# A change to a kernel

A Trainium2 kernel in Tile. Each change is traced through the code before it is run; then its result is given, and at the end why.

## The inputs

From the reference program:

~~~python
D_MODEL = 2048
BATCH = 1
SEQ = 256
DEPTH = 2
N_MIXERS = 2
N_HEADS = 16
HEAD_DIM = D_MODEL // N_HEADS
ROT_DIM = HEAD_DIM // 4
ROPE_THETA = 500000.0
EPS = 1e-6
A_KV_HEADS = 4
IDX_HEADS = 16
IDX_DIM = 64
IDX_ROT_DIM = IDX_DIM // 4
IDX_TOPK_MAX = 256
A_QBLOCK = 128
A_IN = N_HEADS * HEAD_DIM + 2 * A_KV_HEADS * HEAD_DIM + IDX_HEADS * IDX_DIM + IDX_DIM + IDX_HEADS
MOBA_BLOCK = 256
MOBA_TOPK = 3
B_QBLOCK = 32
B_IN = 3 * N_HEADS * HEAD_DIM
D_FF = -(-8 * D_MODEL // (3 * 256)) * 256
N_A = (DEPTH + 1) // 2
N_B = DEPTH // 2
kernel_name = "hybrid_dsa_moba_sandwich_adaln"
_drawn_inputs = setup_inputs
def setup_inputs(seed: int = 0) -> dict:
    key = jax.random.key(seed)
    ks = jax.random.split(key, 13)
    f32 = jnp.float32
    hd = N_HEADS * HEAD_DIM
    x = jax.random.normal(ks[0], (BATCH, SEQ, D_MODEL), f32)
    c = jax.random.normal(ks[1], (BATCH, D_MODEL), f32)
    start = jax.random.randint(ks[2], (BATCH, 1), 0, 4096, dtype=jnp.int32)
    positions = start + jnp.arange(SEQ, dtype=jnp.int32)[None, :]
    a_w_in = jax.random.normal(ks[3], (N_A, D_MODEL, A_IN), f32) * D_MODEL ** -0.5
    a_w_o = jax.random.normal(ks[4], (N_A, hd, D_MODEL), f32) * hd ** -0.5
    b_w_in = jax.random.normal(ks[5], (N_B, D_MODEL, B_IN), f32) * D_MODEL ** -0.5
    b_w_o = jax.random.normal(ks[6], (N_B, hd, D_MODEL), f32) * hd ** -0.5
    ada_w = jax.random.normal(ks[7], (DEPTH, D_MODEL, 6 * D_MODEL), f32) * (0.5 * D_MODEL ** -0.5)
    ada_b = jax.random.normal(ks[8], (DEPTH, 6 * D_MODEL), f32) * 0.01
    norm_g = 1.0 + 0.02 * jax.random.normal(ks[9], (DEPTH, 4, D_MODEL), f32)
    ffn_w_in = jax.random.normal(ks[10], (DEPTH, D_MODEL, 2 * D_FF), f32) * D_MODEL ** -0.5
    ffn_w_out = jax.random.normal(ks[11], (DEPTH, D_FF, D_MODEL), f32) * D_FF ** -0.5
    return {"x": x, "c": c, "positions": positions,
            "a_w_in": a_w_in, "a_w_o": a_w_o, "b_w_in": b_w_in, "b_w_o": b_w_o,
            "ada_w": ada_w, "ada_b": ada_b, "norm_g": norm_g,
            "ffn_w_in": ffn_w_in, "ffn_w_out": ffn_w_out}
def setup_inputs(seed=0):
    import zlib
    import numpy as np
    out = dict(_drawn_inputs(seed))
    spreads = {}
    factors = {}
    for name, (base, spread) in spreads.items():
        noise = np.random.default_rng([zlib.crc32(name.encode()), seed]).standard_normal(out[name].shape)
        drawn = base * np.exp(spread * noise) if base else spread * noise
        out[name] = __import__('jax').numpy.asarray(drawn.astype(out[name].dtype))
    for name, factor in factors.items():
        out[name] = (out[name] * factor).astype(out[name].dtype)
    return out
~~~

## The kernel

This version passes the check below.

~~~python
from contextlib import ExitStack
import numpy as np
import concourse.bass as bass
import concourse.tile as tile
from concourse import mybir
F32 = mybir.dt.float32
F32R = mybir.dt.float32r
I32 = mybir.dt.int32
AF = mybir.ActivationFunctionType
ALU = mybir.AluOpType
AX = mybir.AxisListType
D = 2048
S = 256
P = 128
KT = D // P
DEPTH = 2
N_HEADS = 16
HD = 128
ROT = 32
KV = 4
IH = 16
ID = 64
IROT = 16
TOPK = 64
DFF = 5632
FT = DFF // P
CUTS = (0, 8, 15, 22)
EPS = 1e-6
APART = 4
WARM = 10
THETA = 500000.0
QSCALE = float(HD ** -0.5)
ISCALE = float(IH ** -0.5 * ID ** -0.5)
NEG = -3.0e38
RS = 9.0 / 64.0
GONE = -3.4e38
TWO_PI_HI = 6.28125
TWO_PI_MID = float(np.float32(2 * np.pi - 6.28125).view(np.uint32).__and__(np.uint32(0xFFFFE000)).view(np.float32))
TWO_PI_LO = float(np.float32(2 * np.pi - 6.28125 - TWO_PI_MID))
INV_2PI = float(np.float32(1.0 / (2 * np.pi)))
ROUND_MAGIC = 12582912.0
PI_SAFE = 3.1415925
def trunk(ctx, tc, xT, xn, c, c_cols, pos, consts, mod_b, gains, ada, ada_rows, a_small, a_in, a_o, b_in, b_o, f_in, f_out, out):
    nc = tc.nc
    V, A, T, G = nc.vector, nc.scalar, nc.tensor, nc.gpsimd
    one = ctx.enter_context(tc.tile_pool(name="one", bufs=1))
    blk = ctx.enter_context(tc.tile_pool(name="blk", bufs=20))
    wp = ctx.enter_context(tc.tile_pool(name="wp", bufs=4))
    tmp = ctx.enter_context(tc.tile_pool(name="tmp", bufs=4))
    sm = ctx.enter_context(tc.tile_pool(name="sm", bufs=3))
    psum = ctx.enter_context(tc.tile_pool(name="psum", bufs=5, space=bass.MemoryType.PSUM))
    dram = ctx.enter_context(tc.tile_pool(name="dram", bufs=1, space=bass.MemoryType.DRAM))
    psum_a = ctx.enter_context(tc.tile_pool(name="psum_a", bufs=3, space=bass.MemoryType.PSUM))
    def big(dt=F32, shape=(P, 2, 512)):
        return blk.tile(list(shape), dt, tag="blk", name="blk")
    def t2(shape=(P, 2, 256), dt=F32):
        return tmp.tile(list(shape), dt, tag="t2", name="t2")
    def t1(w=S):
        return tmp.tile([P, w], F32, tag="t1", bufs=8, name="t1")
    def soft(shape):
        return tmp.tile(shape, F32, tag="soft", bufs=3, name="soft")
    def bank():
        return psum_a.tile([P, 512], F32, tag="bank", name="bank")
    def acc():
        return psum.tile([P, 512], F32, tag="acc", name="acc")
    c_b = one.tile([P, D], F32, name="c_b")
    c_row = wp.tile([P, D], F32, tag="ada", bufs=2, name="ada")
    nc.sync.dma_start(c_row[0:1, :], c)
    ones_m = one.tile([P, P], F32, name="ones_m")
    V.memset(ones_m, 1.0 / D)
    x_tile = one.tile([P, KT * S], F32, name="x")
    x = x_tile.rearrange("p (k s) -> p k s", k=KT)
    x_tok = x_tile.rearrange("p (t d) -> p t d", t=2)
    for j in range(0, KT, 4):
        nc.sync.dma_start(x[:, j:j + 4, :], xT[:, j:j + 4, :])
    for i in range(4):
        cb = acc()
        T.matmul(cb, ones_m[0:1, :], c_row[0:1, 512 * i:512 * i + 512], start=True, stop=True)
        A.activation(c_b[:, 512 * i:512 * i + 512], cb, AF.Silu, scale=float(D))
    modraw = one.tile([P, DEPTH * 6 * KT], F32, name="modraw")
    modlate = one.tile([P, 2 * KT], F32, name="modlate")
    def small_inputs():
        modb = one.tile([P, DEPTH * 6 * KT], F32, name="modb")
        nc.sync.dma_start(modb, mod_b)
        gain = one.tile([P, DEPTH * 4 * KT], F32, name="gain")
        nc.sync.dma_start(gain, gains)
        cst = one.tile([P, 4], F32, name="cst")
        nc.sync.dma_start(cst, consts)
        c_col = one.tile([P, KT], F32, name="c_col")
        nc.sync.dma_start(c_col, c_cols)
        A.activation(c_col, c_col, AF.Silu)
        return modb, gain, cst, c_col
    jp = t2((P, P))
    G.iota(jp, pattern=[[1, P]], base=0, channel_multiplier=-1, allow_small_or_imprecise_dtypes=True)
    ident = one.tile([P, P], F32, name="ident")
    V.tensor_scalar(ident, jp, 0.0, None, op0=ALU.is_equal)
    scaled_ident = one.tile([P, P], F32, name="scaled_ident")
    V.tensor_scalar(scaled_ident, ident, RS, None, op0=ALU.mult)
    tri1 = one.tile([P, S], F32, name="tri1")
    V.memset(tri1[:, :P], 0.0)
    tri = tri1[:, P:]
    V.tensor_scalar(tri, jp, 0.0, NEG, op0=ALU.is_gt, op1=ALU.mult)
    def rope_tables(col, cos_t, sin_t):
        posi = tmp.tile([P, S], I32, tag="t2", name="posi")
        nc.sync.dma_start(posi, pos.to_broadcast([P, S]))
        ang = t2((P, S))
        V.tensor_copy(ang, posi)
        V.tensor_scalar(ang, ang, cst[:, col:col + 1], None, op0=ALU.mult)
        n = t2((P, S))
        V.tensor_scalar(n, ang, INV_2PI, ROUND_MAGIC, op0=ALU.mult, op1=ALU.add)
        V.tensor_scalar(n, n, ROUND_MAGIC, None, op0=ALU.subtract)
        for part in (TWO_PI_HI, TWO_PI_MID, TWO_PI_LO):
            V.scalar_tensor_tensor(ang, n, -part, ang, op0=ALU.mult, op1=ALU.add)
        V.tensor_scalar(ang, ang, PI_SAFE, -PI_SAFE, op0=ALU.min, op1=ALU.max)
        A.activation(sin_t, ang, AF.Sin)
        A.activation(n, ang, AF.Sin, scale=0.5)
        V.tensor_mul(n, n, n)
        V.tensor_scalar(cos_t, n, -2.0, 1.0, op0=ALU.mult, op1=ALU.add)
        V.tensor_scalar(sin_t, sin_t, cst[:, col + 1:col + 2], None, op0=ALU.mult)
    def mod_col(layer, part, j):
        i = (layer * 6 + part) * KT + j
        return slice(i, i + 1)
    def ada_tile(layer, part, j):
        w = wp.tile([P, D], F32, tag="ada", bufs=2, name="ada")
        nc.sync.dma_start(w, ada[layer, part * KT + j])
        V.scalar_tensor_tensor(w, w, 1.0, c_b, op0=ALU.mult, op1=ALU.mult,
                               accum_out=modraw[:, mod_col(layer, part, j)])
    def ada_halves(part, j):
        for i, sums in enumerate((modraw, modlate)):
            w = big(F32, (P, D // 2))
            nc.sync.dma_start(w, ada[0, part * KT + j, :, i * (D // 2):(i + 1) * (D // 2)])
            V.scalar_tensor_tensor(w, w, 1.0, c_b[:, i * (D // 2):(i + 1) * (D // 2)], op0=ALU.mult, op1=ALU.mult,
                                   accum_out=sums[:, mod_col(0, part, j)])
    row_bank = []
    def ada_row_tile(layer, part, k):
        w = wp.tile([P, D], F32, tag="ada", bufs=2, name="ada")
        nc.sync.dma_start(w, ada_rows[k])
        if k == 0:
            row_bank.append(acc())
        b = row_bank[-1]
        for q in range(4):
            T.matmul(b[32 * q:32 * q + 32, :], c_col[:, k:k + 1].to_broadcast([P, 32]), w[:, 512 * q:512 * q + 512],
                     start=k == 0, stop=k == KT - 1, tile_position=(0, 32 * q))
        if k < KT - 1:
            return
        rows = t2((P, 512))
        A.activation(rows, b, AF.Copy)
        tb = bank()
        for i in range(4):
            T.transpose(tb[:, i * P:(i + 1) * P], rows[:, i * P:(i + 1) * P], ident)
        i = (layer * 6 + part) * KT
        V.tensor_copy(modraw[:, i:i + KT].rearrange("p (q i) -> p q i", q=4),
                      tb.rearrange("p (i q z) -> p q i z", i=4, q=4)[:, :, :, 0])
    class Pace:
        queue = []
        rate = 0.0
        due = 0.0
        ahead = False
    def ada_steps(n):
        for _ in range(min(n, len(Pace.queue))):
            fn, *args = Pace.queue.pop(0)
            fn(*args)
    def pace(parts, rate):
        assert not Pace.queue, len(Pace.queue)
        Pace.queue = [(ada_tile, layer_, p, j) for layer_, p in parts for j in range(KT)]
        Pace.rate, Pace.due = rate, 0.0
    def tick(dma):
        Pace.due += Pace.rate
        while Pace.due >= 1.0 and Pace.queue:
            Pace.due -= 1.0
            with tc.issue_after(dma.ins):
                ada_steps(1)
    def cols(t, layer, part, per):
        i = (layer * per + part) * KT
        return t[:, i:i + KT]
    def scale_cols(layer, part, norm):
        out = sm.tile([P, KT], F32, tag="cols", name="cols", bufs=8)
        V.tensor_add(out, cols(modraw, layer, part, 6), cols(modb, layer, part, 6))
        V.scalar_tensor_tensor(out, out, 1.0, cols(gain, layer, norm, 4), op0=ALU.add, op1=ALU.mult)
        return out
    def shift_cols(layer, part):
        out = sm.tile([P, KT], F32, tag="cols", name="cols", bufs=8)
        V.tensor_add(out, cols(modraw, layer, part, 6), cols(modb, layer, part, 6))
        return out
    def gate_cols(layer, part, norm):
        out = sm.tile([P, KT], F32, tag="cols", name="cols", bufs=8)
        V.tensor_add(out, cols(modraw, layer, part, 6), cols(modb, layer, part, 6))
        V.tensor_mul(out, out, cols(gain, layer, norm, 4))
        return out
    def row_of(col):
        b = bank()
        T.transpose(b[:KT, :P], col, ident)
        sb = sm.tile([KT, P], F32, tag="row", name="row", bufs=1)
        A.activation(sb, b[:KT, :P], AF.Copy, scale=RS)
        d = dram.tile([1, D], F32, tag="row", name="row_d", bufs=2)
        nc.sync.dma_start(d.rearrange("o (k p) -> (o k) p", p=P), sb)
        halves = [big(F32, (P, D // 2)) for _ in range(2)]
        for i, half in enumerate(halves):
            nc.sync.dma_start(half, d[:, i * (D // 2):(i + 1) * (D // 2)].to_broadcast([P, D // 2]))
        return [halves[g // 2][:, 512 * (g % 2):512 * (g % 2) + 512] for g in range(4)]
    def split(dst_hi, dst_lo, src):
        return A.activation(dst_hi, src, AF.Copy), V.tensor_sub(dst_lo, src, dst_hi)
    def load_split(src, kk, width, own=None, after=None):
        raw = wp.tile([P, kk, width], F32, tag="raw", bufs=5, name="raw")
        dma = nc.sync.dma_start(raw, src)
        if own == "blk":
            hi, lo = (big(F32R, (P, kk, width)) for _ in range(2))
        elif own == "ada":
            both = wp.tile([P, 2, kk, width], F32R, tag="ada", bufs=2, name="ada")
            hi, lo = both[:, 0], both[:, 1]
        else:
            hi = wp.tile([P, kk, width], F32R, tag="hi", bufs=4, name="hi")
            lo = wp.tile([P, kk, width], F32R, tag="lo", bufs=4, name="lo")
        if after:
            with tc.issue_after(after[0].ins):
                A.activation(hi, raw, AF.Copy)
            with tc.issue_after(after[1].ins):
                V.tensor_sub(lo, raw, hi)
        elif Pace.ahead:
            with tc.high_priority(offset=100):
                split(hi, lo, raw)
        else:
            split(hi, lo, raw)
        if not own and not after:
            tick(dma)
        return hi, lo
    class Group:
        def __init__(self, srcs, kk, widths, hs, half=False, new=acc, lone=False):
            self.srcs, self.kk, self.widths, self.hs, self.half = srcs, kk, widths, hs, half
            self.lone = lone
            if half and lone:
                self.acc = [new()[:, :S] for _ in widths]
            elif half:
                self.banks = [new() for _ in widths[::2]]
                self.acc = [self.banks[i // 2][:w, (i % 2) * S:(i % 2 + 1) * S] for i, w in enumerate(widths)]
            else:
                self.acc = [new() for _ in widths]
            self.nk = kk * len(srcs)
        def part(self, i, fs, hi, lo):
            def each():
                for f in fs:
                    o = sum(self.widths[:f])
                    for r in range(self.kk):
                        k = i * self.kk + r
                        yield f, self.acc[f], self.widths[f], k, self.hs(k), hi[:, r, o:o + self.widths[f]], lo[:, r, o:o + self.widths[f]]
            def wide(ends):
                for f, a, w, k, h, w_hi, _ in each():
                    if (k == self.nk - 1) == ends:
                        T.matmul(a[:w, :], w_hi, h, start=k == 0, stop=k == self.nk - 1)
            if self.half:
                for f, a, w, k, h, w_hi, w_lo in each():
                    first = k == 0 and (self.lone or f % 2 == 0)
                    T.matmul(a, w_hi, h[:, :S], start=first, stop=False, skip_group_check=True)
                    T.matmul(a, w_hi, h[:, S:], start=False, stop=False, skip_group_check=True)
                for f, a, w, k, h, w_hi, w_lo in each():
                    T.matmul(a, w_lo, h[:, :S], start=False, stop=k == self.nk - 1, skip_group_check=True)
                return
            wide(False)
            for f, a, w, k, h, _, w_lo in each():
                T.matmul(a[:w, S:], w_lo, h[:, :S], start=False, stop=False)
            wide(True)
        def load(self, i, own=None, after=None):
            return load_split(self.srcs[i], self.kk, sum(self.widths), own, after)
        def step(self, i, halves=None):
            hi, lo = halves or self.load(i)
            self.part(i, range(len(self.widths)), hi, lo)
        def run(self, apart=1):
            n = len(self.srcs) - apart
            for i in range(n):
                self.step(i)
            last = [load_split(self.srcs[i], self.kk, sum(self.widths)) for i in range(n, n + apart)]
            for f in range(len(self.widths)):
                for i, (hi, lo) in enumerate(last):
                    self.part(n + i, [f], hi, lo)
            return self
    def evac(dst, g, f, scale=1.0):
        a, w = g.acc[f], g.widths[f]
        if g.half:
            A.activation(dst, a, AF.Copy, scale=scale)
            return
        r = t1()
        A.activation(r[:w], a[:w, S:], AF.Copy, scale=scale)
        if scale == 1.0:
            V.tensor_add(dst, a[:w, :S], r[:w])
        else:
            V.scalar_tensor_tensor(dst, a[:w, :S], scale, r[:w], op0=ALU.mult, op1=ALU.add)
    class TokenGroup:
        def __init__(self, srcs, kk, hs, new=(acc, acc)):
            self.srcs, self.kk, self.hs = srcs, kk, hs
            self.accs = [f() for f in new]
            self.nk = kk * len(srcs)
        def load(self, i, own=None, after=None):
            return load_split(self.srcs[i], self.kk, 512, own, after)
        def part(self, i, ts, hi, lo):
            for t in ts:
                for r in range(self.kk):
                    k = i * self.kk + r
                    h = self.hs(k)
                    for c in (0, S):
                        T.matmul(self.accs[t], h[:, c + t * P:c + (t + 1) * P], hi[:, r, :],
                                 start=k == 0 and c == 0, stop=False)
            for t in ts:
                for r in range(self.kk):
                    k = i * self.kk + r
                    T.matmul(self.accs[t], self.hs(k)[:, t * P:(t + 1) * P], lo[:, r, :],
                             start=False, stop=k == self.nk - 1)
        def step(self, i, halves=None):
            hi, lo = halves or self.load(i)
            self.part(i, range(2), hi, lo)
        def run(self, apart=0, waiting=()):
            n = len(self.srcs) - apart
            for i in range(n):
                self.step(i)
                while i == 1 and waiting:
                    waiting.pop(0)()
            self.left = [(i, *self.load(i)) for i in range(n, len(self.srcs))]
            return self
        def close(self, t):
            for i, hi, lo in self.left:
                self.part(i, [t], hi, lo)
        def warm(self, other, n):
            i, hi, _ = self.left[-1]
            for r in range(n):
                T.matmul(other.accs[0], self.hs(i * self.kk)[:, :P], hi[:, 0, :], start=True, stop=True)
        def out(self):
            v = big()
            for t in range(2):
                A.activation(v[:, t, :], self.accs[t], AF.Copy)
            return v
    def rsqrt_cols(v, n=2):
        y = sm.tile([P, n], F32, tag="ny", name="ny", bufs=5)
        z = sm.tile([P, n], F32, tag="nu", name="nu")
        m = sm.tile([P, n], F32, tag="nm", name="nm")
        V.tensor_scalar(y.bitcast(I32), v.bitcast(I32), -0.5, 1597463007.0, op0=ALU.mult, op1=ALU.add)
        V.tensor_scalar(m, v, RS, None, op0=ALU.mult)
        for w in (v, m):
            for t in range(n):
                c = slice(t, t + 1)
                V.scalar_tensor_tensor(z[:, c], y[:, c], w[:, c], y[:, c], op0=ALU.mult, op1=ALU.mult)
            V.scalar_tensor_tensor(z, z, -10.0 / 3.0, z, op0=ALU.add, op1=ALU.mult)
            end = V.scalar_tensor_tensor(y, z, 5.0, y, op0=ALU.add, op1=ALU.mult)
        return y, end
    def by_token(y):
        rb = bank()
        for t in range(2):
            T.matmul(rb[:, t * P:(t + 1) * P], y[:, t:t + 1].to_broadcast([P, P]), scaled_ident, start=True, stop=True)
        r = tmp.tile([P, S], F32, tag="r", bufs=1, name="r")
        A.activation(r, rb[:, :S], AF.Copy)
        return r
    def pick(ps, i):
        return ps.rearrange("p (t c) -> p t c", t=4)[:, 2 * i:2 * i + 2, 0]
    def sum_rows(ps, i, sq, start=True, stop=True):
        for t in range(2):
            T.matmul(ps[:, (2 * i + t) * P:(2 * i + t + 1) * P], sq[:, t * P:(t + 1) * P], ones_m,
                     start=start and t == 0, stop=stop and t == 1, skip_group_check=True)
    def bc(r, n):
        return r[:, None, :].to_broadcast([P, n, S])
    def x_norm():
        ps = bank()
        for j in range(0, KT, 2):
            sq = t2()
            A.activation(sq, x[:, j:j + 2, :], AF.Square)
            V.tensor_add(sq[:, 0, :], sq[:, 0, :], sq[:, 1, :])
            sum_rows(ps, 0, sq[:, 0, :], j == 0, j == KT - 2)
        v = sm.tile([P, 2], F32, tag="x2", bufs=1, name="x2")
        V.tensor_scalar(v, pick(ps, 0), EPS, None, op0=ALU.add)
        return by_token(rsqrt_cols(v)[0]), v
    class Tail:
        def __init__(self, g_c, x2=None):
            self.row, self.x2, self.y = row_of(g_c), x2, None
            self.st = sm.tile([P, 6, 4], F32, tag="st", name="st", bufs=2)
            self.r1, self.r2 = [None] * 2, [None] * 2
        def take(self, g, grp, ts=(0, 1), kept=None):
            if self.y is None:
                self.y = kept or []
            if len(self.y) == g:
                self.y.append(big())
            for t in ts:
                self.one(g, t, grp.accs[t], kept)
            if g == 2:
                n = 2 if self.x2 is None else 6
                self.three = sm.tile([P, 6], F32, tag="three", name="three", bufs=2)
                V.tensor_reduce(self.three[:, :n], self.st[:, :n, 0:3], axis=AX.X, op=ALU.add)
                V.tensor_scalar(self.three[:, 0:2], self.three[:, 0:2], D * EPS, None, op0=ALU.add)
        def one(self, g, t, y, kept):
            out = self.y[g][:, t, :]
            if kept:
                s = t2((P, 512))
                V.tensor_add(s, y, out)
                y = s
            sums = [self.st[:, 2 * i + t, g:g + 1] for i in range(3)]
            A.activation(t2((P, 512)), y, AF.Square, accum_out=sums[0])
            V.tensor_mul(out, y, self.row[g])
            if self.x2 is not None:
                V.scalar_tensor_tensor(t2((P, 512)), out, 1.0, x_tok[:, t, 512 * g:512 * g + 512], op0=ALU.mult,
                                       op1=ALU.mult, accum_out=sums[1])
                A.activation(t2((P, 512)), out, AF.Square, accum_out=sums[2])
        def total(self, i, t, scale):
            v = sm.tile([P, 1], F32, tag="tot%d" % i, name="tot")
            n = 2 * i + t
            V.tensor_scalar(v, self.st[:, n, 3:4], self.three[:, n:n + 1], scale, op0=ALU.add, op1=ALU.mult)
            return v
        def norms(self, t):
            r1, end = rsqrt_cols(self.total(0, t, 1.0 / D), 1)
            self.r1[t] = r1
            if self.x2 is None:
                return end
            xy, gg = self.total(1, t, 2.0 / D), self.total(2, t, 1.0 / D)
            v = sm.tile([P, 1], F32, tag="nv", name="nv")
            V.scalar_tensor_tensor(v, gg, r1, xy, op0=ALU.mult, op1=ALU.add)
            V.scalar_tensor_tensor(v, v, r1, self.x2[:, t:t + 1], op0=ALU.mult, op1=ALU.add)
            V.tensor_scalar(v, v, EPS, None, op0=ALU.max)
            self.r2[t], end = rsqrt_cols(v, 1)
            return end
        def add_to_x(self, t, f, w):
            xs = x_tok[:, t, f:f + w]
            y = self.y[f // 512][:, t, f % 512:f % 512 + w]
            V.scalar_tensor_tensor(xs, y, self.r1[t], xs, op0=ALU.mult, op1=ALU.add)
            return xs
        def finish(self, grp, kept):
            n = 2
            grp.close(0)
            self.take(3, grp, [0], kept)
            end = self.norms(0)
            grp.close(1)
            sums = [acc() for _ in range(n)]
            for g in range(n):
                T.matmul(sums[g], ident, x_tok[:, 1, 512 * g:512 * g + 512], start=True, stop=False)
            with tc.issue_after(end.ins):
                self.take(3, grp, [1], kept)
                self.norms(1)
            for t in range(2):
                if t:
                    diag = t1()[:, :P]
                    V.tensor_scalar(diag, ident, self.r1[1], None, op0=ALU.mult)
                for g in range(4):
                    xs = x_tok[:, t, 512 * g:512 * g + 512]
                    if t and g < n:
                        T.matmul(sums[g], diag, self.y[g][:, t, :], start=False, stop=True)
                        A.activation(xs, sums[g], AF.Copy)
                    else:
                        self.add_to_x(t, 512 * g, 512)
                    nc.sync.dma_start(out[t * P:(t + 1) * P, 512 * g:512 * g + 512], xs)
    def cross(tail, last, kept, a_c, s_c, groups, squares):
        h = []
        gs = groups(lambda k: h[k // 2][:, k % 2, :])
        halves = [[g.load(jj, own=own) for g in gs] for jj, own in enumerate(("ada", "blk"))]
        a_r = sm.tile([P, KT], F32, tag="cols", name="cols", bufs=8)
        V.tensor_scalar(a_r, a_c, RS, None, op0=ALU.mult)
        scaled = {}
        def unit(jj, t):
            w = 256 if jj < 2 else 512
            if w == 256 or jj % 2 == 0:
                xs = tail.add_to_x(t, 256 * jj, w)
                scaled[t] = t1() if w == 256 else t2((P, 512))
                A.activation(scaled[t], xs, AF.Copy, scale=tail.r2[t])
            b = bank()
            for i in range(2):
                c = P * i + (256 * jj) % w
                T.transpose(b[:, i * P:(i + 1) * P], scaled[t][:, c:c + P], ident)
            if t == 0:
                h.append(big(F32R))
            f = t1().rearrange("p (i s) -> p i s", i=2)
            c, d = (slice(2 * jj + i, 2 * jj + i + 1) for i in range(2))
            V.tensor_scalar(f[:, 0, :], b[:, :P], a_r[:, c], s_c[:, c], op0=ALU.mult, op1=ALU.add)
            A.activation(f[:, 1, :], b[:, P:2 * P], AF.Identity, scale=a_r[:, d], bias=s_c[:, d])
            return split(h[jj][:, :, t * P:(t + 1) * P], h[jj][:, :, S + t * P:S + (t + 1) * P], f)
        def parts(jj, t):
            for g, hl in zip(gs, halves[jj]):
                g.part(jj, [t], *hl)
        last.close(0)
        tail.take(3, last, [0], kept)
        end = tail.norms(0)
        unit(0, 0)
        last.close(1)
        last.warm(gs[0], WARM)
        with tc.issue_after(end.ins):
            tail.take(3, last, [1], kept)
        unit(1, 0)
        parts(0, 0)
        parts(1, 0)
        end = tail.norms(1)
        after = unit(0, 1)
        with tc.issue_after(end.ins):
            unit(1, 1)
        parts(0, 1)
        parts(1, 1)
        for jj in range(2, KT // 2):
            halves.append([g.load(jj, after=after if jj == 2 else None) for g in gs])
            with tc.issue_after(end.ins):
                for t in range(2):
                    unit(jj, t)
            for t in range(2):
                parts(jj, t)
        x2 = None
        if squares:
            sx = sm.tile([P, 2, 4], F32, tag="sx", name="sx", bufs=1)
            for t in range(2):
                for g in range(4):
                    A.activation(t2((P, 512)), x_tok[:, t, 512 * g:512 * g + 512], AF.Square, accum_out=sx[:, t, g:g + 1])
            x2 = sm.tile([P, 2], F32, tag="x2", bufs=1, name="x2")
            V.tensor_reduce(x2, sx, axis=AX.X, op=ALU.add)
            V.tensor_scalar(x2, x2, 1.0 / D, EPS, op0=ALU.mult, op1=ALU.add)
        return h, gs, x2
    SWAP16 = [(i + 16) % 32 for i in range(32)]
    SWAP8 = [(i + 8) % 16 if i < 16 else i for i in range(32)]
    def rope_heads(t):
        q, s, u = t1(), t1(), t1()
        for j in range(4):
            A.activation(q[ROT * j:ROT * (j + 1), :], t[0:ROT, j, :], AF.Copy)
        V.stream_shuffle(out=s, in_=q, mask=SWAP16)
        V.tensor_mul(s, s, sin_q)
        V.tensor_mul(u, q, cos_q)
        V.tensor_add(u, u, s)
        for j in range(4):
            A.activation(t[0:ROT, j, :], u[ROT * j:ROT * (j + 1), :], AF.Copy)
    def rope_index(t, m):
        s = t2()[:, :m, :]
        V.stream_shuffle(out=s, in_=t, mask=SWAP8)
        V.tensor_mul(s, s, bc(sin_i, m))
        u = t2()[:, :m, :]
        V.tensor_mul(u, t, bc(cos_i, m))
        V.tensor_add(t, u, s)
    def attend(q, v, heads, o_tiles, mask0, mask1):
        o_tiles += [big(F32R) for _ in range(2)]
        first = bank()
        for n, (qi, kt, vc, h) in enumerate(heads):
            T.matmul(first[:, n * P:(n + 1) * P], q[:, qi, 0:P], kt[:, 0:P], start=True, stop=True)
        second = []
        for half in range(2):
            b = bank()
            for n in range(2):
                qi, kt, vc, h = heads[2 * half + n]
                T.matmul(b[:, n * S:(n + 1) * S], q[:, qi, P:2 * P], kt, start=True, stop=True)
            second.append(b)
        def softmax(ps, m, width, mask):
            p = soft([P, m, width])
            mx = sm.tile([P, m], F32, tag="mx", name="mx")
            rs = sm.tile([P, m], F32, tag="rs", name="rs")
            for i in range(m):
                V.tensor_tensor_reduce(p[:, i, :], ps[:, i * width:(i + 1) * width], mask, 1.0, NEG, ALU.add, ALU.max,
                                       mx[:, i:i + 1])
            V.tensor_scalar(mx, mx, -1.0, None, op0=ALU.mult)
            for i in range(m):
                A.activation(p[:, i, :], p[:, i, :], AF.Exp, bias=mx[:, i:i + 1], accum_out=rs[:, i:i + 1])
            V.reciprocal(rs, rs)
            for i in range(m):
                A.activation(p[:, i, :], p[:, i, :], AF.Copy, scale=rs[:, i:i + 1])
            return p
        p0 = softmax(first, 4, P, mask0)
        for half in range(2):
            p1 = softmax(second[half], 2, S, mask1)
            for n in range(2):
                qi, kt, vc, h = heads[2 * half + n]
                pt = bank()
                T.transpose(pt[:, 0:P], p0[:, 2 * half + n, :], ident)
                T.transpose(pt[:, P:2 * P], p1[:, n, 0:P], ident)
                T.transpose(pt[:, 2 * P:3 * P], p1[:, n, P:2 * P], ident)
                ps = tmp.tile([P, 3 * P], F32, tag="pT", bufs=2, name="pT")
                A.activation(ps, pt[:, :3 * P], AF.Copy)
                o = bank()
                T.matmul(o[:, 0:S], v[:, 0, vc], ps[:, 0:S], start=True, stop=False)
                T.matmul(o[:, P:S], v[:, 1, vc], ps[:, S:S + P], start=False, stop=True)
                dst = o_tiles[h // 2]
                split(dst[:, h % 2, :S], dst[:, h % 2, S:], o[:, :S])
    def ffn_groups(layer, which):
        return lambda hs: [TokenGroup([f_in[layer, n, i] for i in range(KT // 2)], 2, hs) for n in which]
    def activate(grp, act):
        uts = []
        for t in range(2):
            gt, ut = t1(), t1()
            A.activation(gt, grp.accs[t][:, 256:], AF.Silu)
            V.tensor_mul(ut, grp.accs[t][:, :256], gt)
            uts.append(ut)
        def turn():
            b = bank()
            for t in range(2):
                for i in range(2):
                    T.transpose(b[:, i * S + t * P:i * S + (t + 1) * P], uts[t][:, i * P:(i + 1) * P], ident)
            split(act[:, :, :S], act[:, :, S:], b.rearrange("p (i s) -> p i s", i=2))
        return turn
    def ffn(layer, h, first, tail):
        hs = lambda k: h[k // 2][:, k % 2, :]
        ready = list(first)
        parts = list(zip(CUTS, CUTS[1:]))
        kept = []
        for n, (start, end) in enumerate(parts):
            acts, waiting = [], []
            for i in range(start, end):
                grp = ready.pop(0) if ready else ffn_groups(layer, [i])(hs)[0].run(waiting=waiting)
                acts.append(big(F32R))
                waiting.append(activate(grp, acts[-1]))
            ends = n == len(parts) - 1
            if ends:
                tail = tail()
            for g in range(4):
                grp = TokenGroup([f_out[layer, g, i] for i in range(start, end)], 2,
                                 lambda k: acts[k // 2][:, k % 2, :]).run(APART if ends and g == 3 else 0, waiting)
                if ends and g < 3:
                    tail.take(g, grp, kept=kept)
                elif not ends:
                    if n == 0:
                        kept.append(big())
                    for t in range(2):
                        if n == 0:
                            A.activation(kept[g][:, t, :], grp.accs[t], AF.Copy)
                        else:
                            V.tensor_add(kept[g][:, t, :], grp.accs[t], kept[g][:, t, :])
        return tail, grp, kept
    def ada_in(jj):
        for j in (2 * jj, 2 * jj + 1):
            for p in (1, 0):
                ada_halves(p, j)
    ada_in(0)
    modb, gain, cst, c_col = small_inputs()
    r, x2 = x_norm()
    cos_q = one.tile([P, S], F32, name="cos_q")
    sin_q = one.tile([P, S], F32, name="sin_q")
    h = []
    hs = lambda k: h[k // 2][:, k % 2, :]
    grp_i = [Group([a_in[n, i] for i in range(8)], 2, [P] * 4, hs, half=True) for n in range(2)]
    grp_k = Group([a_in[2, i] for i in range(8)], 2, [P] * 4, hs, half=True, new=bank)
    grp_v = TokenGroup([a_in[3, i] for i in range(8)], 2, hs, (acc, bank))
    qi_t = [big(F32, (P, 4, S)) for _ in range(2)]
    for jj in range(KT // 2):
        if jj == 2:
            rope_tables(0, cos_q, sin_q)
        if jj == 5:
            index = big(F32, (P, 4, S))
            cos_i, sin_i = index[:, 0, :], index[:, 1, :]
            rope_tables(2, cos_i, sin_i)
        if jj < KT // 2 - 1:
            ada_in(jj + 1)
        j = 2 * jj
        a_c = sm.tile([P, 2], F32, tag="ac", name="ac")
        s_c = sm.tile([P, 2], F32, tag="sc", name="sc")
        cs = slice(KT + j, KT + j + 2)
        V.tensor_add(a_c, modraw[:, cs], modb[:, cs])
        V.tensor_add(s_c, modraw[:, j:j + 2], modb[:, j:j + 2])
        V.tensor_add(a_c, a_c, modlate[:, cs])
        V.tensor_add(s_c, s_c, modlate[:, j:j + 2])
        V.scalar_tensor_tensor(a_c, a_c, 1.0, gain[:, j:j + 2], op0=ALU.add, op1=ALU.mult)
        ht = big(F32R)
        f = t2()
        V.tensor_mul(f, x[:, j:j + 2, :], bc(r, 2))
        for i in range(2):
            A.activation(f[:, i, :], f[:, i, :], AF.Identity, scale=a_c[:, i:i + 1], bias=s_c[:, i:i + 1])
        split(ht[:, :, :S], ht[:, :, S:], f)
        h.append(ht)
        for g in grp_i:
            g.step(jj)
        grp_k.step(jj)
        grp_v.step(jj)
    for i in range(4):
        evac(qi_t[0][:, i, :], grp_i[0], i)
    grp_s = Group([a_small[i] for i in range(2)], 8, [ID + IH], hs, half=True)
    for i in range(2):
        grp_s.step(i)
    Pace.ahead = True
    pace([(0, 4), (0, 3)], 0.75)
    rows = [(ada_row_tile, 0, 2, k) for k in range(KT)]
    Pace.queue = [t for i in range(4) for t in Pace.queue[2 * i:2 * i + 2] + rows[4 * i:4 * i + 4]] + Pace.queue[8:]
    Pace.due = 5.0
    ada_steps(3)
    ki_t = t2()[:, 0:1, :]
    sw = t1()
    evac(sw[0:ID + IH], grp_s, 0)
    nc.sync.dma_start(ki_t[0:ID, 0, :], sw[0:ID])
    nc.sync.dma_start(ki_t[ID:2 * ID, 0, :], sw[0:ID])
    rope_index(ki_t, 1)
    wi_ps = bank()
    for t in range(2):
        T.transpose(wi_ps[:, t * IH:(t + 1) * IH], sw[ID:ID + IH, t * P:(t + 1) * P], ident[ID:ID + IH, ID:ID + IH])
    wi = sm.tile([P, 2 * IH], F32, tag="wi", bufs=1, name="wi")
    A.activation(wi, wi_ps[:, :2 * IH], AF.Copy, scale=ISCALE)
    for n in range(2):
        for i in range(4):
            if n:
                evac(qi_t[n][:, i, :], grp_i[n], i)
        for i in (0, 2):
            rope_index(qi_t[n][:, i:i + 2, :], 2)
    k_t = big(F32, (P, 4, S))
    for i in range(4):
        evac(k_t[:, i, :], grp_k, i)
    v_t = grp_v.out()
    masks = []
    for t in range(2):
        width = (t + 1) * P
        isc = index[:, 2 + t, :width]
        for quad in range(IH // 4):
            for i in range(2):
                b = bank()
                for n in range(2):
                    pair = 2 * quad + n
                    T.matmul(b[:, n * width:(n + 1) * width],
                             qi_t[pair // 4][i * ID:(i + 1) * ID, pair % 4, t * P:(t + 1) * P],
                             ki_t[i * ID:(i + 1) * ID, 0, :width], start=True, stop=True)
                rl = t2((P, 2, width))
                A.activation(rl, b[:, :2 * width].rearrange("p (m w) -> p m w", m=2), AF.Relu)
                for n in range(2):
                    col = t * IH + 2 * (2 * quad + n) + i
                    if quad == 0 and i == 0 and n == 0:
                        V.tensor_scalar(isc, rl[:, 0, :], wi[:, col:col + 1], None, op0=ALU.mult)
                    else:
                        V.scalar_tensor_tensor(isc, rl[:, n, :], wi[:, col:col + 1], isc, op0=ALU.mult, op1=ALU.add)
        V.tensor_add(isc[:, t * P:], isc[:, t * P:], tri)
        for _ in range(TOPK // 8):
            m8 = sm.tile([P, 8], F32, tag="m8", name="m8")
            V.max(out=m8, in_=isc)
            V.match_replace(out=isc, in_to_replace=m8, in_values=isc, imm_value=GONE)
        V.tensor_scalar(isc, isc, -3.35e38, NEG, op0=ALU.is_gt, op1=ALU.mult)
        V.tensor_tensor(isc[:, t * P:], isc[:, t * P:], tri, op=ALU.min)
        masks.append(isc)
    for t in range(2):
        nc.sync.dma_start(x_tok[:, t, :], xn[t * P:(t + 1) * P, :])
    rope_heads(k_t)
    o_t = []
    for hg in range(4):
        q_t = big(F32, (P, 4, S))
        g = Group([a_in[4 + hg, i] for i in range(8)], 2, [P] * 4, hs, half=True).run()
        for i in range(4):
            evac(q_t[:, i, :], g, i, QSCALE)
        rope_heads(q_t)
        attend(q_t, v_t,
               [(i, k_t[:, hg, :], slice(hg * HD, (hg + 1) * HD), 4 * hg + i) for i in range(4)],
               o_t, *masks)
    def out_proj(w, o_t, tail):
        for g in range(4):
            grp = TokenGroup([w[g, i] for i in range(8)], 2, lambda k: o_t[k // 2][:, k % 2, :]).run(APART if g == 3 else 0)
            if g < 3:
                tail.take(g, grp)
        return tail, grp, None
    Pace.ahead = False
    Pace.rate = 0.5
    end = out_proj(a_o, o_t, Tail(gate_cols(0, 2, 1), x2))
    h, first, x2 = cross(*end, scale_cols(0, 4, 2), shift_cols(0, 3), ffn_groups(0, (0, 1)), True)
    pace([(0, 5), (1, 1), (1, 0), (1, 2)], 0.36)
    end = ffn(0, h, first, lambda: Tail(gate_cols(0, 5, 3), x2))
    def b_group(n, hs, new=acc):
        return Group([b_in[n, i] for i in range(8)], 2, [P] * 4, hs, new=new)
    def v_groups(which):
        return lambda hs: [TokenGroup([b_in[8 + n, i] for i in range(8)], 2, hs) for n in which]
    h, first, x2 = cross(*end, scale_cols(1, 1, 0), shift_cols(1, 0), v_groups((0, 1)), True)
    hs = lambda k: h[k // 2][:, k % 2, :]
    pace([(1, 4), (1, 3)], 0.5)
    o_t = []
    v_ready = [g.out() for g in first]
    for hg in range(4):
        k_t = big(F32, (P, 4, S))
        q_t = big(F32, (P, 4, S))
        g = b_group(4 + hg, hs).run()
        for i in range(4):
            evac(k_t[:, i, :], g, i)
        rope_heads(k_t)
        g = b_group(hg, hs).run()
        for i in range(4):
            evac(q_t[:, i, :], g, i, QSCALE)
        rope_heads(q_t)
        v_t = v_ready.pop(0) if v_ready else v_groups([hg])(hs)[0].run().out()
        attend(q_t, v_t,
               [(i, k_t[:, i, :], slice(i * HD, (i + 1) * HD), 4 * hg + i) for i in range(4)],
               o_t, tri, tri1)
    end = out_proj(b_o, o_t, Tail(gate_cols(1, 2, 1), x2))
    h, first, _ = cross(*end, scale_cols(1, 4, 2), shift_cols(1, 3), ffn_groups(1, (0, 1)), False)
    pace([(1, 5)], 0.12)
    tail, last, kept = ffn(1, h, first, lambda: Tail(gate_cols(1, 5, 3)))
    tail.finish(last, kept)
def _chunks(w, kk=2):
    k, n = w.shape
    return np.ascontiguousarray(w.reshape(k // (P * kk), kk, P, n // 512, 512).transpose(3, 0, 2, 1, 4))
def _columns(v):
    return np.ascontiguousarray(v.reshape(-1, P).T)
def _constants():
    out = np.zeros((P, 4), np.float32)
    def fill(col, base, half):
        f = np.float32(THETA) ** (-np.arange(half, dtype=np.float32) / np.float32(half))
        out[base:base + half, col] = f
        out[base + half:base + 2 * half, col] = f
        out[base:base + half, col + 1] = -1.0
        out[base + half:base + 2 * half, col + 1] = 1.0
    for n in range(P // ROT):
        fill(0, ROT * n, ROT // 2)
    fill(2, 0, IROT // 2)
    fill(2, ID, IROT // 2)
    return out
def kernel(x, c, positions, a_w_in, a_w_o, b_w_in, b_w_o, ada_w, ada_b, norm_g, ffn_w_in, ffn_w_out):
    import concourse.bacc as bacc
    from concourse.bass_utils import run_bass_kernel_spmd
    x, c, positions, a_w_in, a_w_o, b_w_in, b_w_o, ada_w, ada_b, norm_g, ffn_w_in, ffn_w_out = (
        np.asarray(v) for v in
        (x, c, positions, a_w_in, a_w_o, b_w_in, b_w_o, ada_w, ada_b, norm_g, ffn_w_in, ffn_w_out))
    aw = a_w_in[0]
    n_q, n_kv, n_qi = N_HEADS * HD, KV * HD, IH * ID
    q0, k0, v0, i0 = 0, n_q, n_q + n_kv, n_q + 2 * n_kv
    ki0 = i0 + n_qi
    a_in = _chunks(np.concatenate([aw[:, i0:ki0], aw[:, k0:v0], aw[:, v0:i0], aw[:, q0:k0]], axis=1))
    a_small = np.ascontiguousarray(aw[:, ki0:ki0 + ID + IH].reshape(2, 8, P, ID + IH).transpose(0, 2, 1, 3))
    f_in = []
    for l in range(DEPTH):
        u = ffn_w_in[l][:, :DFF].reshape(D, DFF // 256, 1, 256)
        g = ffn_w_in[l][:, DFF:].reshape(D, DFF // 256, 1, 256)
        f_in.append(_chunks(np.concatenate([u, g], axis=2).reshape(D, 2 * DFF)))
    f_out = [_chunks(ffn_w_out[l]) for l in range(DEPTH)]
    arrays = {
        "xT": np.ascontiguousarray(x[0].T.reshape(KT, P, S).transpose(1, 0, 2)),
        "xn": np.ascontiguousarray(x[0]),
        "c": np.ascontiguousarray(c),
        "c_cols": _columns(c),
        "pos": np.ascontiguousarray(positions),
        "consts": _constants(),
        "mod_b": _columns(ada_b),
        "gains": _columns(norm_g),
        "ada": np.ascontiguousarray(ada_w.transpose(0, 2, 1)).reshape(DEPTH, 6 * KT, P, D),
        "ada_rows": np.ascontiguousarray(ada_w[0].reshape(KT, P, 6, D)[:, :, 2, :]),
        "a_small": a_small,
        "a_in": a_in,
        "a_o": _chunks(a_w_o[0]),
        "b_in": _chunks(b_w_in[0]),
        "b_o": _chunks(b_w_o[0]),
        "f_in": np.stack(f_in),
        "f_out": np.stack(f_out),
    }
    nc = bacc.Bacc("TRN2", target_bir_lowering=False, num_devices=1)
    args = [nc.dram_tensor(n, a.shape, mybir.dt.from_np(a.dtype), kind="ExternalInput").ap() for n, a in arrays.items()]
    out = nc.dram_tensor("out", (S, D), F32, kind="ExternalOutput").ap()
    with tile.TileContext(nc) as tc, ExitStack() as ctx:
        trunk(ctx, tc, *args, out)
    r = run_bass_kernel_spmd(nc, [arrays], core_ids=[0])
    return np.asarray(r.results[0]["out"])[None]
~~~

## The check

Each version is built for the chip and then run in the instruction-level simulator with its race detector on. The run must end, and the outputs must be finite and agree with the reference within bounds. A version can fail by a data race, a semaphore race, a deadlock, NaN or inf, wrong values, a read of memory that it has not written, or a refusal by the build. The simulator fills memory that was never written with NaN and refuses most reads of bytes that still belong to an earlier tile. Tile gives a tile its slot at its first write; tiles of one tag take their slots in the order in which the code first writes them, while other ready work may be reordered; a deadlock over slots is found when the kernel is built.

## Change 1, to the kernel above

~~~diff
--- before.py
+++ after.py
@@ -1,4 +1,5 @@
 from contextlib import ExitStack
+from functools import cached_property
 import numpy as np
 import concourse.bass as bass
 import concourse.tile as tile
@@ -286,9 +287,11 @@
             V.scalar_tensor_tensor(dst, a[:w, :S], scale, r[:w], op0=ALU.mult, op1=ALU.add)
     class TokenGroup:
         def __init__(self, srcs, kk, hs, new=(acc, acc)):
-            self.srcs, self.kk, self.hs = srcs, kk, hs
-            self.accs = [f() for f in new]
+            self.srcs, self.kk, self.hs, self.new = srcs, kk, hs, new
             self.nk = kk * len(srcs)
+        @cached_property
+        def accs(self):
+            return [f() for f in self.new]
         def load(self, i, own=None, after=None):
             return load_split(self.srcs[i], self.kk, 512, own, after)
         def part(self, i, ts, hi, lo):
@@ -372,9 +375,7 @@
             self.r1, self.r2 = [None] * 2, [None] * 2
         def take(self, g, grp, ts=(0, 1), kept=None):
             if self.y is None:
-                self.y = kept or []
-            if len(self.y) == g:
-                self.y.append(big())
+                self.y = kept or [big() for _ in range(4)]
             for t in ts:
                 self.one(g, t, grp.accs[t], kept)
             if g == 2:
@@ -441,10 +442,12 @@
                     else:
                         self.add_to_x(t, 512 * g, 512)
                     nc.sync.dma_start(out[t * P:(t + 1) * P, 512 * g:512 * g + 512], xs)
-    def cross(tail, last, kept, a_c, s_c, groups, squares):
+    def ahead(groups):
         h = []
         gs = groups(lambda k: h[k // 2][:, k % 2, :])
-        halves = [[g.load(jj, own=own) for g in gs] for jj, own in enumerate(("ada", "blk"))]
+        return h, gs, [[g.load(jj, own=own) for g in gs] for jj, own in enumerate(("ada", "blk"))]
+    def cross(tail, last, kept, first, a_c, s_c, squares):
+        h, gs, halves = first
         a_r = sm.tile([P, KT], F32, tag="cols", name="cols", bufs=8)
         V.tensor_scalar(a_r, a_c, RS, None, op0=ALU.mult)
         scaled = {}
@@ -476,20 +479,20 @@
         last.warm(gs[0], WARM)
         with tc.issue_after(end.ins):
             tail.take(3, last, [1], kept)
-        unit(1, 0)
+        before = unit(1, 0)
         parts(0, 0)
         parts(1, 0)
         end = tail.norms(1)
         after = unit(0, 1)
         with tc.issue_after(end.ins):
-            unit(1, 1)
+            before = [before, unit(1, 1)]
         parts(0, 1)
         parts(1, 1)
         for jj in range(2, KT // 2):
             halves.append([g.load(jj, after=after if jj == 2 else None) for g in gs])
-            with tc.issue_after(end.ins):
-                for t in range(2):
-                    unit(jj, t)
+            for t in range(2):
+                with tc.issue_after(before[t][1].ins):
+                    before[t] = unit(jj, t)
             for t in range(2):
                 parts(jj, t)
         x2 = None
@@ -579,7 +582,7 @@
                     T.transpose(b[:, i * S + t * P:i * S + (t + 1) * P], uts[t][:, i * P:(i + 1) * P], ident)
             split(act[:, :, :S], act[:, :, S:], b.rearrange("p (i s) -> p i s", i=2))
         return turn
-    def ffn(layer, h, first, tail):
+    def ffn(layer, h, first, tail, groups=None):
         hs = lambda k: h[k // 2][:, k % 2, :]
         ready = list(first)
         parts = list(zip(CUTS, CUTS[1:]))
@@ -594,6 +597,8 @@
             if ends:
                 tail = tail()
             for g in range(4):
+                if ends and g == 3 and groups:
+                    then = ahead(groups)
                 grp = TokenGroup([f_out[layer, g, i] for i in range(start, end)], 2,
                                  lambda k: acts[k // 2][:, k % 2, :]).run(APART if ends and g == 3 else 0, waiting)
                 if ends and g < 3:
@@ -606,7 +611,7 @@
                             A.activation(kept[g][:, t, :], grp.accs[t], AF.Copy)
                         else:
                             V.tensor_add(kept[g][:, t, :], grp.accs[t], kept[g][:, t, :])
-        return tail, grp, kept
+        return tail, grp, kept, groups and then
     def ada_in(jj):
         for j in (2 * jj, 2 * jj + 1):
             for p in (1, 0):
@@ -724,23 +729,25 @@
         attend(q_t, v_t,
                [(i, k_t[:, hg, :], slice(hg * HD, (hg + 1) * HD), 4 * hg + i) for i in range(4)],
                o_t, *masks)
-    def out_proj(w, o_t, tail):
+    def out_proj(w, o_t, tail, groups):
         for g in range(4):
+            if g == 3:
+                first = ahead(groups)
             grp = TokenGroup([w[g, i] for i in range(8)], 2, lambda k: o_t[k // 2][:, k % 2, :]).run(APART if g == 3 else 0)
             if g < 3:
                 tail.take(g, grp)
-        return tail, grp, None
+        return tail, grp, None, first
     Pace.ahead = False
     Pace.rate = 0.5
-    end = out_proj(a_o, o_t, Tail(gate_cols(0, 2, 1), x2))
-    h, first, x2 = cross(*end, scale_cols(0, 4, 2), shift_cols(0, 3), ffn_groups(0, (0, 1)), True)
+    end = out_proj(a_o, o_t, Tail(gate_cols(0, 2, 1), x2), ffn_groups(0, (0, 1)))
+    h, first, x2 = cross(*end, scale_cols(0, 4, 2), shift_cols(0, 3), True)
     pace([(0, 5), (1, 1), (1, 0), (1, 2)], 0.36)
-    end = ffn(0, h, first, lambda: Tail(gate_cols(0, 5, 3), x2))
+    def v_groups(which):
+        return lambda hs: [TokenGroup([b_in[8 + n, i] for i in range(8)], 2, hs) for n in which]
+    end = ffn(0, h, first, lambda: Tail(gate_cols(0, 5, 3), x2), v_groups((0, 1)))
     def b_group(n, hs, new=acc):
         return Group([b_in[n, i] for i in range(8)], 2, [P] * 4, hs, new=new)
-    def v_groups(which):
-        return lambda hs: [TokenGroup([b_in[8 + n, i] for i in range(8)], 2, hs) for n in which]
-    h, first, x2 = cross(*end, scale_cols(1, 1, 0), shift_cols(1, 0), v_groups((0, 1)), True)
+    h, first, x2 = cross(*end, scale_cols(1, 1, 0), shift_cols(1, 0), True)
     hs = lambda k: h[k // 2][:, k % 2, :]
     pace([(1, 4), (1, 3)], 0.5)
     o_t = []
@@ -760,10 +767,10 @@
         attend(q_t, v_t,
                [(i, k_t[:, i, :], slice(i * HD, (i + 1) * HD), 4 * hg + i) for i in range(4)],
                o_t, tri, tri1)
-    end = out_proj(b_o, o_t, Tail(gate_cols(1, 2, 1), x2))
-    h, first, _ = cross(*end, scale_cols(1, 4, 2), shift_cols(1, 3), ffn_groups(1, (0, 1)), False)
+    end = out_proj(b_o, o_t, Tail(gate_cols(1, 2, 1), x2), ffn_groups(1, (0, 1)))
+    h, first, _ = cross(*end, scale_cols(1, 4, 2), shift_cols(1, 3), False)
     pace([(1, 5)], 0.12)
-    tail, last, kept = ffn(1, h, first, lambda: Tail(gate_cols(1, 5, 3)))
+    tail, last, kept, _ = ffn(1, h, first, lambda: Tail(gate_cols(1, 5, 3)))
     tail.finish(last, kept)
 def _chunks(w, kk=2):
     k, n = w.shape
~~~

### Trace

1. The hunks, in order.
- `cached_property` is imported.
- `TokenGroup` stores `new`, and `accs` (PSUM tags `acc`/`bank`) is made at first access.
- `Tail.take` makes four `blk` tiles at once instead of one per g.
- `ahead(groups)` takes the first two weight loads out of `cross`: jj=0 into tag `ada`, jj=1 into tag `blk`.
- `cross` receives these as `first`. Its units for jj>=2 are ordered after `before[t][1]` instead of `end`.
- `ffn` and `out_proj` call `ahead` just before the g==3 `TokenGroup` runs, and return its result.
- `v_groups` moves up, and the call sites follow.

2. Lazy `accs`. `ahead` only calls `g.load`, which reads `srcs` and `kk`, so no PSUM tile is made there. The first access for `gs[0]` is `last.warm(gs[0], WARM)`, which writes with `start=True`; for `gs[1]` it is `parts(0, 0)`, whose k==0, c==0 matmul has `start=True`. `hs` is a lambda over `h`, the list that `ahead` returns and `cross` fills under the same name. The property closes cleanly.

3. `take`: with `kept` None, `self.y` holds four handles, each given a slot at its first write in `one`. `kept` in the last `ffn` part already has 4 entries, so `len(self.y) == g` was never met there. No index changes.

4. `before`: `unit` returns the pair from `split`, (activation, tensor_sub). `before = unit(1, 0)`, later `[before, unit(1, 1)]`, and `before[t][1].ins` is the vector subtraction. The edges point at instructions already traced. Data dependencies on `r2` and `scaled` are still tracked by Tile. Nothing is lost here.

5. Slots of tag `ada`. `tag="ada", bufs=2` is shared by `c_row`, `ada_tile`, `ada_row_tile` and `load_split(own="ada")`. `ffn_groups(0, (0, 1))` gives two groups, so jj=0 writes two `both` tiles of 2*2*512*4 = 8192 bytes each, the size of a [P, 2048] row. They fill both slots. Their last readers are `parts(0, 0)` and `parts(0, 1)` in `cross`. Question: is any `ada_tile` still to be written between `ahead` and those readers, and does the reader depend on it?

6. Counting the queue. `pace([(0, 4), (0, 3)], 0.75)` makes 32 entries; interleaving adds 16 `ada_row_tile` entries: 8 + 16 + 24 = 48, ending with (0, 3), j = 0..15. `Pace.due = 5.0`, then `ada_steps(3)` leaves 45. `tick` runs once for each load with neither `own` nor `after`. The hg loop has 4 groups, each with 7 steps and 1 held load: 32 ticks. The first tick makes due 5.75 and pops 5; all 32 pop 5 + 24 = 29, leaving 16 and due 0.

7. `Pace.rate = 0.5`, then `out_proj`: g = 0, 1, 2 give 24 ticks and 12 pops, leaving 4: (0, 3) with j = 12, 13, 14, 15. At g == 3 `ahead(groups)` is traced now; its loads carry `own`, so none ticks. Then `.run(APART)` does 4 steps and 4 held loads, 8 ticks, 4 pops. So the last four `ada_tile` writes come in the code after the two `both` tiles. Before the change, all 16 were popped before `cross` made the `both` tiles, so the same total of 32 * 0.5 = 16 ended exactly in time.

8. Does the release depend on these four? `shift_cols(0, 3)` is `V.tensor_add(out, cols(modraw, layer, part, 6), ...)` over all 16 columns of part 3, columns j = 12..15 included. Those columns are written by `accum_out=modraw[:, mod_col(layer, part, j)]` of the four late tiles. The result is `s_c`, read in `unit(0, 0)` by `V.tensor_scalar(f[:, 0, :], ..., a_r[:, c], s_c[:, c], ...)`. That feeds `split` into `h[0]`, which `parts(0, 0)` reads in its matmuls with the `both` halves.

9. The chain closes. `ada_tile` j=12 must DMA into an `ada` slot. Tiles of one tag take slots in code order, so the two `both` tiles come first and hold both. They are freed only after `parts(0, 0)` and `parts(0, 1)`. Those wait on `h[0]`, which waits on `s_c`, which waits on `modraw` from j=12. Could reordering of other ready work break this? No: every edge is a data dependency or a slot, none is queue order. Could `both` be first written later than the `ada_tile`? Its writer `A.activation(hi, raw, AF.Copy)` is traced inside `ahead`, earlier in the code. The cycle stands on every schedule.

10. The other two kinds of call. In `ffn(0, ...)` the queue is 64 at 0.36; 20 `f_in` groups bring 160 ticks and `f_out` 88. It empties near tick 178, while g == 3 of the last part starts at tick 241, so nothing is pending. For `out_proj(b_o, ...)`, 32 entries at 0.5 need 64 ticks, and the heads give 2*16 + 2*24 = 80, so it is empty too. Only the first use has the cycle.

11. `blk` near the first g == 3: `o_t` 8, `tail.y` 3 written and 1 to come, row halves 2, `ahead` 4, in all 18 of 20. `h` tiles follow as `o_t` is freed. This is not the limit.

12. Weighing: the lazy PSUM tiles, `take` and the new edges hold. The first `ahead` takes both `ada` slots with four `ada_tile` writes outstanding, on whose sums its own readers depend. The forecast is a deadlock over slots, found by the build before any value is computed.

Verdict before the run: it deadlocks (chance of passing: 4 in 100).

### Result

The version deadlocked.

~~~text
DeadlockException: Deadlock detected!
Tile ada_3866 (needed by I-3867, InstDMACopy from kernel.py::126) is waiting for a slot of tag 'ada' (without tag= or offset=, a tile's tag is its name) of pool 'wp' (bufs=2); all of that tag's slots are held by ada_3820, ada_3825.
Tile raw_4309 (needed by I-4310, InstDMACopy from kernel.py::206) is waiting for a slot of tag 'raw' (without tag= or offset=, a tile's tag is its name) of pool 'wp' (bufs=5); all of that tag's slots are held by raw_4191, raw_4197, raw_4250, raw_4256, raw_4303.
If the tiles on a line above must be live at the same time, raise bufs= for their tag or give some of them another tag.
  line 833, in kernel: with tile.TileContext(nc) as tc, ExitStack() as ctx:
~~~

## Trying a fix

Steps 7 to 9 found it: `ada_3866` is likely the `ada_tile` with j = 12, and `ada_3820` and `ada_3825` the two `both` tiles, filling bufs=2. A repair must empty the queue within the 24 ticks before `ahead`; a higher `Pace.rate` does so and keeps the early loads.

~~~diff
--- before.py
+++ after.py
@@ -739,5 +739,5 @@
         return tail, grp, None, first
     Pace.ahead = False
-    Pace.rate = 0.5
+    Pace.rate = 0.75
     end = out_proj(a_o, o_t, Tail(gate_cols(0, 2, 1), x2), ffn_groups(0, (0, 1)))
     h, first, x2 = cross(*end, scale_cols(0, 4, 2), shift_cols(0, 3), True)
~~~

With 16 entries left and due 0, 0.75 a tick pops the last at tick 22, two before `ahead`, so no `ada_tile` follows the `both` tiles. The other two `ahead` calls meet empty queues. The `raw` line should go with the first. A slot fault hidden in `blk` is the main risk: 8 `o_t`, 4 `y`, 2 row halves, 4 weight halves and 2 `h` make exactly 20, and `last.close` frees `o_t` before `h[2]`. Chance of passing: 88 in 100.

The patched version passed the check.

The run confirms that the whole deadlock is gone, the `raw` line of the message included, though `raw` keeps `bufs=5`; the patched version was not run on a chip. The patch cures the fault and keeps every hunk of the change. It gives up some spread: the 16 entries now go out over 22 loads, none beside the g == 3 loads. The other two `ahead` calls need no mending. Line 126 of the changed file is the DMA of `ada_tile`, and by the counts of step 7 the first such tile after the `both` tiles is j = 12. The "must" in the try is too strict: emptying the queue before `ahead` is one way to break the cycle, and a later call of `ahead` would break it as well; that was not run.

## Why change 1 failed

The check states the rule that decides the case: tiles of one tag are first written, and so take slots, in code order. At least one slot of a prefetch that fills the tag must therefore be freed by readers that do not depend on a later tile of that tag. Before the change, the `both` tiles were made in `cross`, after all the loads of `out_proj`, so the paced entries were already written.

On a chip. The build stops while the instructions are being ordered, so no program exists and nothing reaches a chip.

The trace in hindsight. The forecast was right. Steps 5 to 9 decided it, and their counts hold when recounted: 48, 45, 29, 16, 12 and 4.

Step 10 has one false number: "starts at tick 241". 160 + 88 - 7 = 241 loads come before that g == 3 run, so its first tick is 242; the queue of 64 is still empty by tick 178.

The patched version keeps the lazy `accs`, the four tiles in `take` and the `before` edges, so it passes with them all in place; no run tested one of these hunks alone.

To carry over. When a prefetch that fills all slots of a tag is moved earlier, find the tiles of that tag that are now first written after it (here by counting the entries left in the paced queue), and check whether the readers that free the prefetch's slots depend on what is computed from those tiles.
